# A change to a kernel

A Trainium2 kernel in raw Bass. Each change is traced through the code before it is run; then its result is given, and at the end why.

## The inputs

From the reference program:

~~~python
D_MODEL = 1024
BATCH = 1
SEQ = 256
DEPTH = 1
PLE_DIM = 256
MIX_WIDTH = D_MODEL
GDN_WIDTH = MIX_WIDTH // 2
HGRN_WIDTH = MIX_WIDTH - GDN_WIDTH
HEAD_DIM = 128
GDN_HEADS = GDN_WIDTH // HEAD_DIM
HGRN_HEADS = HGRN_WIDTH // HEAD_DIM
CONV_WIDTH = 4
GDN_CHUNK = 64
HGRN_CHUNK = 16
D_FF = 4 * D_MODEL
EPS = 1e-6
OFF_GDN_QKV = 0
OFF_GDN_Z = OFF_GDN_QKV + 3 * GDN_WIDTH
OFF_GDN_A = OFF_GDN_Z + GDN_WIDTH
OFF_GDN_B = OFF_GDN_A + GDN_HEADS
OFF_HG_F = OFF_GDN_B + GDN_HEADS
OFF_HG_I = OFF_HG_F + HGRN_WIDTH
OFF_HG_Q = OFF_HG_I + HGRN_WIDTH
OFF_HG_G = OFF_HG_Q + HGRN_WIDTH
IN_COLS = OFF_HG_G + HGRN_WIDTH
N_META = 16
D_MIX = D_MODEL
D_SC = D_MIX // 2
D_CF = D_MIX - D_SC
N_GROUPS_SC = 8
N_GROUPS_CF = 8
SC_WIDTH = 3
CF_WIDTH = 31
D_IN = 3 * D_SC + 2 * D_CF
PEER_HEADS = 8
PEER_N_KEYS = 128
PEER_N_EXPERTS = PEER_N_KEYS * PEER_N_KEYS
PEER_D_KEY = 256
PEER_D_HALF = PEER_D_KEY // 2
PEER_TOPK = 16
PEER_CHUNK = 256
_drawn_inputs = setup_inputs
def setup_inputs(seed=0):
    out = dict(first_inputs(seed))
    for name, value in second_inputs(seed + 1).items():
        if name != "x":
            out[name + "_2"] = value
    return out
def setup_inputs(seed=0):
    import zlib
    import numpy as np
    out = dict(_drawn_inputs(seed))
    spreads = {}
    factors = {'gdn_a_log': 3.465,
     'gdn_dt_bias': 7.044,
     'gdn_norm': 3.982,
     'hgrn_norm': 3.323,
     'post_mix_norm': 2.894,
     'pre_mlp_norm': 3.158,
     'post_mlp_norm': 9.367,
     'ple_norm': 17.365,
     'norm_mix_g_2': 3.244,
     'cf_conv_b_2': 10.276,
     'cf_ln_g_2': 26.144,
     'cf_ln_b_2': 25.012,
     'out_norm_g_sc_2': 29.18,
     'out_norm_g_cf_2': 25.795,
     'norm_ffn_g_2': 19.804,
     'final_norm_g_2': 8.018}
    for name, (base, spread) in spreads.items():
        noise = np.random.default_rng([zlib.crc32(name.encode()), seed]).standard_normal(out[name].shape)
        drawn = base * np.exp(spread * noise) if base else spread * noise
        out[name] = __import__('jax').numpy.asarray(drawn.astype(out[name].dtype))
    for name, factor in factors.items():
        out[name] = (out[name] * factor).astype(out[name].dtype)
    return out
~~~

## The kernel

This version passes the check below. Parts that the changes do not touch are left out, as marked.

~~~python
from contextlib import ExitStack
import concourse.bass as bass
from concourse import mybir
F32 = mybir.dt.float32
U32 = mybir.dt.uint32
F32R = mybir.dt.float32r
BF16 = mybir.dt.bfloat16
ALU = mybir.AluOpType
ACT = mybir.ActivationFunctionType
AX_X = mybir.AxisListType.X
P = 128
D = 1024
T = 256
NT = T // P
KD = D // P
HALF = 512
NH = 4
NC = NH * NT
META = 16
FF = 4096
EPS = 1e-6
SC_TAPS, CF_TAPS, GDN_TAPS = 3, 31, 4
NHH = 16
TOPK = 16
PEER_H = 8
N_KEYS = 128
LEVELS = 7
BIG = 1e30
LOWEST = -3.4028235e38
R = 4
S = 2
TILES_FQ = 8
TILES_QKV = 12
TILES_ZI = 8
TILES_G = 4
TILES_OUT = 8
MLP_ROUNDS = FF // P // 8
G_QKV = TILES_FQ
G_ZI = G_QKV + TILES_QKV
G_G = G_ZI + TILES_ZI
G_OUT = G_G + TILES_G
G_MLP = G_OUT + TILES_OUT
G_PLE = G_MLP + MLP_ROUNDS * 16
G_GATE = G_PLE + 2
G_IN2 = G_GATE + 8
G_OUT2 = G_IN2 + 20
G_WQ = G_OUT2 + 8
G_KEYS = G_WQ + 16
G_PEER = G_KEYS + 2
G_END = G_PEER + 2 * N_KEYS
PAD = 2
PEER_BODY = 4
G_V = G_PEER + N_KEYS
U_TOP = NHH * NT
U_SUMS = U_TOP + (PEER_H + 1) * NT
U_PICKED = 76
assert G_PEER % R == 0 and G_MLP % R == 0 and G_END % R == 0 and PEER_BODY % R == 0
COLS = {}
_at = 0
for _name, _n in (("pre_mix", 8), ("head_norm", 2), ("pre_mlp", 8), ("mix2", 8), ("ffn2", 8),
                  ("gdn_conv", 12 * GDN_TAPS), ("sc_conv", 4 * SC_TAPS), ("cf_conv", 4 * CF_TAPS),
# ... lines 62 to 64 left out
NCOLS = _at
C_IDENT, C_ONES, C_TRI, C_LAST = 0, 128, 256, 384
C_MASK = 512
C_MASKT = C_MASK + LEVELS * P
C_BIAS = C_MASKT + LEVELS * P
C_BIAST = C_BIAS + P
C_IOTA = C_BIAST + P
C_IOTA16 = C_IOTA + P
C_NEGHALF = C_IOTA16 + 16
C_EPS = C_NEGHALF + 16
NCONST = C_EPS + 1
def two_stack_kernel(nc, x_in, pT_in, consts_in, cols_in, rows_in, small_in, wab_in, meta_in,
                     stream_in, out):
    ctx = ExitStack()
    with ctx:
        def sb(name, shape, dt=F32):
            return ctx.enter_context(nc.sbuf_tensor(name, shape, dt))
        def sem(name):
            return ctx.enter_context(nc.semaphore(name))
        ARENA = 32768
        arena_at = (nc.sbuf_base + 31) // 32 * 32
        arena = sb("arena", [P, ARENA])
        ring = sb("ring", [P, R, D])
        w_hi = sb("w_hi", [P, S, D], F32R)
        w_lo = sb("w_lo", [P, S, D], F32R)
# ... lines 90 to 95 left out
        idxT = sb("idxT", [P, 3, T])
        hot1, hot2 = (consts[:, at:at + 1024].rearrange("p (a n e) -> p a n e", a=2, n=4)
                      for at in (C_TRI, C_TRI + 1024))
# ... lines 99 to 101 left out
        bank = [ctx.enter_context(nc.psum_tensor(f"bank{b}", [P, HALF], F32)) for b in range(8)]
# ... lines 103 to 117 left out
        def split_area(name, *shape):
            n = 1
            for x in shape:
                n *= x
            both = []
            taken[0] = (taken[0] + 7) // 8 * 8
            for part in ("hi", "lo"):
                t = nc.alloc_sbuf_tensor_at(f"{name}_{part}", [P, *shape], F32R, offset=arena_at + 4 * taken[0])
                area(n)
                both.append(t)
            return both
# ... lines 129 to 187 left out
        act_all = arena[:, :].rearrange("p (e t) -> p e t", t=T)
        u_free = 84
# ... lines 190 to 205 left out
        ones = consts[:, C_ONES:C_ONES + P]
        iota = consts[:, C_IOTA:C_IOTA + P]
# ... lines 208 to 214 left out
        def block_scale(n, k):
            if n == 1:
                return col("head_norm", k // NH)
            return col(block_cols[n], k) if block_cols[n] else 1.0
        def conv_c(blk, c):
            return conv[:, blk + c // 2, (c % 2) * P:(c % 2 + 1) * P]
        def pair(buf, m):
            return buf[:, 2 * m:2 * m + 2, :].rearrange("p t n -> p (t n)")
        def cc(buf, c):
            return buf[:, c:c + 1]
        def quad(buf, b):
            return buf[:, 4 * b:4 * b + 4, :]
        def bank4(b):
            return bank[b][:, :].rearrange("p (c n) -> p c n", c=4)
        def over(a, n):
            return a.unsqueeze(1).to_broadcast([P, n, a.shape[-1]])
        def spread(a, n):
            return a.unsqueeze(2).to_broadcast([P, a.shape[-1], n])
        def col(name, i):
            return cols[:, COLS[name] + i:COLS[name] + i + 1]
# ... lines 235 to 256 left out
        rstd = [mstat[:, 84:86], mstat[:, 86:88]]
        mss = mstat[:, 88:92]
        zeros = sb("zeros", [P, P // 2])
        slot_full = [sem(f"slot_full{s}") for s in range(R)]
        hi_done = sem("hi_done")
        lo_done = sem("lo_done")
        hi_used = sem("hi_used")
        tiles_done = sem("tiles_done")
# ... lines 265 to 310 left out
        pk_full, pk_out, hot1_ready, hot2_ready, g_full, w_out = (
            sem("pk_full"), sem("pk_out"), sem("hot1_ready"), sem("hot2_ready"), sem("g_full"), sem("w_out"))
        gel_out, wgt_out, peer_full = sem("gel_out"), sem("wgt_out"), sem("peer_full")
        wab_split, pT_high, pT_split = sem("wab_split"), sem("pT_high"), sem("pT_split")
        mid_step, wgt_step = sem("mid_step"), sem("wgt_step")
        dist2_ready, square2_ready = sem("dist2_ready"), sem("square2_ready")
        yT_high, yT_ready, qT_high = sem("yT_high"), sem("yT_ready"), sem("qT_high")
        Y_AT = [5, 6, 7, 8, 1, 2, 3, 4]
        block = ctx.enter_context(nc.Block())
        @block.sync
        def _(sp_eng):
            for s in range(R):
                sp_eng.dma_start(ring[:, s, :], stream_in[s]).then_inc(slot_full[s], 16)
            with sp_eng.Fori(1, G_END // R) as i:
                for s in range(R):
                    sp_eng.wait_ge(lo_done, i * R + (s - R + 1))
                    sp_eng.dma_start(ring[:, s, :], stream_in[bass.ds(i * R + s, 1), :, :].rearrange("a p n -> p (a n)"))\
                          .then_inc(slot_full[s], 16)
            for s in range(PAD):
                sp_eng.wait_ge(lo_done, G_END + s - R + 1)
                sp_eng.dma_start(ring[:, s, :], stream_in[G_END + s]).then_inc(slot_full[s], 16)
            sp_eng.wait_ge(normed_done, 2 * 6 + 2)
            sp_eng.dma_start(out.rearrange("b (t p) d -> p (b t) d", p=P), normed).then_inc(out_done, 16)
            sp_eng.wait_ge(out_done, 16)
        @block.tensor
        def _(pe):
            def tile(g):
                pe.wait_ge(hi_done, g + 1)
                return g % S, g + 1
            def product(o, a, b, first, last):
                nc.tensor.matmul(o, a[0], b[0], start=first, stop=False)
                nc.tensor.matmul(o, a[0], b[1], start=False, stop=False)
                return nc.tensor.matmul(o, a[1], b[0], start=False, stop=last)
            def cut(parts, o):
                return parts[0][:, o], parts[1][:, o]
            def hT_cut(k, o):
                return hT_hi[:, k, o], hT_lo[:, k, o]
            def hT_block(n, k):
                pe.wait_ge(tr_lo, KD * n + k + 1)
            def transposes(n):
                src = transposed[n]
                def block(k, t):
                    o = (k % 2) * T + t * P
                    return nc.tensor.transpose(bank[k // 2][:, o:o + P], src[:, t, k * P:(k + 1) * P], ident)
                pe.wait_ge(normed_done, 2 * n + 1)
                for k in range(KD):
                    block(k, 0)
                pe.wait_ge(normed_done, 2 * n + 2)
                for b in range(4):
                    block(2 * b, 1)
                    block(2 * b + 1, 1).then_inc(tr_full, 1)
# ... lines 362 to 377 left out
            def out_block(w, o, cols_of, stage=None):
                blocks = iter(range(KD))
                passes(w, [(o, hT_cut(k, cols_of), slice(k * P, (k + 1) * P), True, k == 0, k == KD - 1)
                           for k in range(KD)],
                       None if stage is None else lambda: hT_block(stage, next(blocks)))
            def row_tile(w, lhs_of, b0, first, last):
                passes(w, [(bank[b0 + 2 * t + c][:, :], lhs_of(t), slice(c * HALF, (c + 1) * HALF), False, first, last)
                           for t in range(NT) for c in range(2)])
            def rows_out(g0, n, lhs, b0=0, stage=None):
                for k in range(n):
                    w = tile(g0 + k)
                    if stage is not None:
                        hT_block(stage, k)
                    row_tile(w, lambda t: lhs(k, t), b0, k == 0, k == n - 1)
            def hT_lhs(k, t):
                return hT_cut(k, slice(t * P, (t + 1) * P))
# ... lines 394 to 399 left out
            def free_a(m):
                if m < 4:
                    pe.wait_ge(meta_out, 1)
                elif m - 4 < 8:
                    pe.wait_ge(fq_out, m - 3)
                else:
                    pe.wait_ge(conv_out, m - 4 - 8 + 1)
# ... lines 407 to 512 left out
            def heads(b, lhs, rhs_of):
                for hd in range(NH):
                    mm = nc.tensor.matmul(bank[b][:, hd * P:(hd + 1) * P], lhs(hd), rhs_of(hd), start=True, stop=True)
                return mm
            def hcol(buf):
                return lambda hd: buf[:, hd * P:(hd + 1) * P]
# ... lines 519 to 534 left out
            def open_sums(opening):
                for b in range(4):
                    mm = nc.tensor.matmul(bank[b][:, :], zb, zb.unsqueeze(1).to_broadcast([P, HALF // P, P]),
                                          start=opening, stop=not opening)
                return mm
# ... lines 540 to 562 left out
            def taken_in2(j):
                if j < 8:
                    pe.wait_ge(gg_out if j % 2 == 0 else u_out, j // 2 + 1)
                else:
                    pe.wait_ge((cg_out, m_out, bg_out)[(j - 8) % 3], (j - 8) // 3 + 1)
# ... lines 568 to 575 left out
            def column_sums(b, operand):
                for k in range(NH):
                    mm = nc.tensor.matmul(bank[b][:, 0:T], ones, operand[:, k, :], start=(k == 0), stop=(k == NH - 1))
                return mm
# ... lines 580 to 590 left out
            for m in range(NHH):
# ... lines 592 to 594 left out
                out_block(w, bank[4 + m % 4][:, 0:T], slice(0, T), 5 if m == 0 else None)
            pe.wait_ge(qT_out, NHH)
            for n in range(2):
                slot, low = tile(G_KEYS + n)
                pe.wait_ge(lo_done, low)
                for t in range(NT):
                    for q in range(8):
# ... lines 602 to 607 left out
                high.then_inc(hi_used, 1)
                mm.then_inc(tiles_done, 1)
            pe.wait_ge(sc_out, 8)
            with pe.Fori(0, N_KEYS // PEER_BODY) as i:
                for j in range(PEER_BODY):
                    g = G_PEER + j
                    pe.wait_ge(hi_done, i * PEER_BODY + (g + 1))
                    pe.wait_ge(gel_out, i * PEER_BODY + j + 1)
                    out_block((g % S, i * PEER_BODY + (g + 1)), bank[4 + j][:, 0:T], slice(0, T))
            pe.wait_ge(picked_done, NT)
            for j in range(3):
                for t in range(NT):
                    mm = nc.tensor.transpose(bank[j][:, t * P:(t + 1) * P], picked[:, t, j, :], ident)
            mm.then_inc(pk_full, 1)
            pe.sem_inc(g_full, 2)
            pe.wait_ge(pk_out, 1)
            with pe.Fori(0, T // 8) as i:
                for half in range(2):
                    pe.wait_ge(hot1_ready, i * 2 + half + 1)
                    pe.wait_ge(hot2_ready, i * 2 + half + 1)
                    pe.wait_ge(w_out, i * 2 + half + 1)
                    for n in range(4):
                        mm = nc.tensor.matmul(bank[half][:, n * P:(n + 1) * P], hot2[:, half, n, :],
                                              hot1[:, half, n, :], start=True, stop=True)
                    mm.then_inc(g_full, 1)
            pe.wait_ge(w_out, 2 + T // 4)
            open_sums(True)
            with pe.Fori(0, N_KEYS // PEER_BODY) as i:
                for j in range(PEER_BODY):
                    g = G_V + j
                    pe.wait_ge(hi_done, i * PEER_BODY + (g + 1))
                    pe.wait_ge(wgt_out, i * PEER_BODY + j + 1)
                    row_tile((g % S, i * PEER_BODY + (g + 1)),
# ... lines 641 to 644 left out
        def _(act):
            steps = [0]
            def link(ins):
                ins.then_inc(act_step, 1)
                steps[0] += 1
                act.wait_ge(act_step, steps[0])
            def squares(n, halves, updates=None):
                if n:
                    act.wait_ge(ssq_done, 4 * n)
                for q, a in enumerate(halves):
                    if updates and q % 2 == 0:
                        act.wait_ge(added, updates - 1 + q // 2)
                    nc.scalar.activation(normed[:, q // 2, (q % 2) * HALF:(q % 2 + 1) * HALF], a, ACT.Square,
                                         accum_out=ssq[n % 2][:, q:q + 1]).then_inc(ssq_done, 1)
            def his(g0, n):
                for g in range(g0, g0 + n):
                    hi(g + S)
            def halves(buf):
                return [buf[:, t, c * HALF:(c + 1) * HALF] for t in range(NT) for c in range(2)]
            def blocks_out(n):
                for k in range(KD):
                    if k % 2 == 0:
                        act.wait_ge(tr_full, 4 * n + k // 2 + 1)
                    src = bank[k // 2][:, (k % 2) * T:(k % 2 + 1) * T]
                    nc.scalar.activation(hT_hi[:, k, hT_at[n]:hT_at[n] + T], src, ACT.Copy, scale=block_scale(n, k))\
                        .then_inc(tr_hi, 1)
            def hi(g, round_=0, per=0):
                act.wait_ge(slot_full[g % R], round_ * (16 * per // R) + 16 * (g // R + 1))
                if g >= S:
                    act.wait_ge(hi_used, round_ * per + (g - S + 1))
                    act.wait_ge(lo_done, round_ * per + (g - S + 1))
                nc.scalar.activation(w_hi[:, g % S, :], ring[:, g % R, :], ACT.Copy).then_inc(hi_done, 1)
# ... lines 677 to 704 left out
            def conv_silu(m):
                act.wait_ge(conv_out, m + 1)
                nc.scalar.activation(conv[:, m, :], conv[:, m, :], ACT.Silu).then_inc(silu_out, 1)
# ... lines 708 to 845 left out
            for m in range(NHH):
                his(G_WQ + m, 1)
                act.wait_ge(tiles_done, G_WQ + m + 1)
                nc.scalar.activation(qT_hi[:, m, :], bank[4 + m % 4][:, 0:T], ACT.Copy).then_inc(qT_high, 1)
            his(G_KEYS, 2)
            act.wait_ge(tiles_done, G_KEYS + 2)
            for b in range(8):
                nc.scalar.activation(scores[:, 4 * b:4 * b + 4, :], bank4(b), ACT.Copy)\
                    .then_inc(sc_out, 1)
            def gelu_rounds(first, last):
                with act.Fori(first, last) as i:
                    for j in range(PEER_BODY):
                        g = G_PEER + j
                        hi(g + S, i, PEER_BODY)
                        act.wait_ge(tiles_done, i * PEER_BODY + (g + 1))
                        nc.scalar.activation(act_all[:, bass.ds(i * PEER_BODY + j, 1), :].rearrange("p a t -> p (a t)"),
                                             bank[4 + j][:, 0:T], ACT.Gelu_apprx_tanh).then_inc(gel_out, 1)
            gelu_rounds(0, U_SUMS // PEER_BODY + 1)
            act.wait_ge(gate_in, 1)
            nc.scalar.activation(top, topx, ACT.Exp).then_inc(gate_exp, 1)
            gelu_rounds(U_SUMS // PEER_BODY + 1, u_free // PEER_BODY)
            act.wait_ge(picked_done, NT)
            gelu_rounds(u_free // PEER_BODY, N_KEYS // PEER_BODY)
            with act.Fori(0, T // 8) as i:
                for half in range(2):
                    rows_e2 = hot2[:, half, :, :].rearrange("p n e -> p (n e)")
                    act.wait_ge(dist2_ready, i * 2 + half + 1)
                    nc.scalar.activation(rows_e2, rows_e2, ACT.Square).then_inc(square2_ready, 1)
                    act.wait_ge(square2_ready, i * 2 + half + 1)
                    nc.scalar.activation(rows_e2, rows_e2, ACT.Relu, scale=-1.0, bias=ones[:, 0:1]).then_inc(hot2_ready, 1)
            def wgt_high(j, at):
                nc.scalar.activation(wgt_hi[:, j % 2, :], act_all[:, at, :], ACT.Copy).then_inc(wgt_step, 1)
            act.wait_ge(w_out, 2 + T // 4)
            wgt_high(0, 0)
            wgt_high(1, 1)
            with act.Fori(0, N_KEYS // PEER_BODY - 1) as i:
                for j in range(PEER_BODY):
                    hi(G_V + j + S, i, PEER_BODY)
                    act.wait_ge(tiles_done, i * PEER_BODY + (G_V + j + 1))
                    nc.scalar.activation(wgt_hi[:, j % 2, :],
                                         act_all[:, bass.ds(i * PEER_BODY + (j + 2), 1), :].rearrange("p a t -> p (a t)"),
                                         ACT.Copy).then_inc(wgt_step, 1)
            for n in range(N_KEYS - PEER_BODY, N_KEYS):
                hi(G_V + n + S)
                if n + 2 < N_KEYS:
                    act.wait_ge(tiles_done, G_V + n + 1)
                    wgt_high(n, n + 2)
            act.wait_ge(peer_full, 1)
# ... lines 894 to 897 left out
        def _(pool):
            steps = [0]
            def link(ins):
                ins.then_inc(pool_step, 1)
                steps[0] += 1
                pool.wait_ge(pool_step, steps[0])
            def inv_rms(n):
                pool.wait_ge(ssq_done, 4 * (n + 1))
                q = ssq[n % 2].rearrange("p (t c) -> p t c", t=NT)
                link(nc.gpsimd.tensor_tensor(ms[n % 2], q[:, :, 0], q[:, :, 1], ALU.add))
                link(nc.gpsimd.tensor_scalar(ms[n % 2], ms[n % 2], 1.0 / D, EPS, ALU.mult, ALU.add))
                nc.gpsimd.tensor_tensor(rstd[n % 2], ms[n % 2], neghalf[:, 0:NT], ALU.pow).then_inc(rstd_done, 1)
            pool.wait_ge(front_in, 80)
            inv_rms(0)
            pool.wait_ge(meta_sq, 1)
            link(nc.gpsimd.tensor_scalar(mss[0:META, 1:2], mss[0:META, 0:1], 1.0 / D, EPS, ALU.mult, ALU.add))
            nc.gpsimd.tensor_tensor(mss[0:META, 2:3], mss[0:META, 1:2], neghalf[0:META, 0:1], ALU.pow)\
                .then_inc(meta_rstd, 1)
            for l in range(1, LEVELS + 1):
                pool.wait_ge(att_out, l + 1)
                pool.wait_ge(att_sum, l)
                nc.gpsimd.tensor_tensor(attT, attT, atmp[:, l % 2, :, :], ALU.add).then_inc(att_sum, 1)
            pool.wait_ge(nsum_out, 1)
            nc.gpsimd.tensor_tensor(rqk, rqk, neghalf, ALU.pow).then_inc(rqk_done, 1)
            with pool.Fori(0, LEVELS) as i:
                pool.wait_ge(kk_out, 1)
                pool.wait_ge(decays, 2)
                pool.wait_ge(t_out, i * 2 + 1)
                nc.gpsimd.tensor_tensor(lvl, lmat, consts[:, bass.ds(i * P + C_MASK, P)].unsqueeze(1).to_broadcast([P, NC, P]),
                                        ALU.mult).then_inc(lvl_ready, 1)
            pool.wait_ge(hsum_done, 1)
            link(nc.gpsimd.tensor_scalar(hsum, hsum, 1.0 / P, EPS, ALU.mult, ALU.add))
            nc.gpsimd.tensor_tensor(hr, hsum, neghalf, ALU.pow).then_inc(hr_done, 1)
            for n in range(1, 6):
                inv_rms(n)
            pool.wait_ge(lo_done, G_IN2 + 8 + S)
            for g in range(G_IN2 + 8 + S, G_OUT2 + S):
                pool.wait_ge(hi_done, g + 1)
                pool.wait_ge(tiles_done, g - S + 1)
                nc.gpsimd.tensor_tensor(w_lo[:, g % S, :], ring[:, g % R, :], w_hi[:, g % S, :].bitcast(F32),
                                        ALU.subtract).then_inc(lo_done, 1)
            inv_rms(6)
            pool.wait_ge(pk_out, 1)
            with pool.Fori(0, T // 8) as i:
                for half in range(2):
                    pool.wait_ge(g_full, i * 2 + half + 1)
                    nc.gpsimd.tensor_tensor(hot2[:, half, :, :], over(iota, 4),
                                            spread(idxT[:, 1, bass.ds(i * 8 + 4 * half, 4)], P), ALU.subtract)\
                        .then_inc(dist2_ready, 1)
            inv_rms(7)
        @block.vector
        def _(dve):
            steps = [0]
            def link(ins):
                ins.then_inc(dve_step, 1)
                steps[0] += 1
                dve.wait_ge(dve_step, steps[0])
            def normalise(n, stage):
                dve.wait_ge(rstd_done, n + 1)
                for t in range(NT):
                    nc.vector.tensor_scalar(normed[:, t, :], h[:, t, :], rstd[n % 2][:, t:t + 1], None, ALU.mult)\
                        .then_inc(normed_done, 1)
            def blocks_out(n):
                for k in range(KD):
                    if k % 2 == 0:
                        dve.wait_ge(tr_hi, KD * n + k + 2)
                    src = bank[k // 2][:, (k % 2) * T:(k % 2 + 1) * T]
                    o = slice(hT_at[n], hT_at[n] + T)
                    nc.vector.scalar_tensor_tensor(hT_lo[:, k, o], src, block_scale(n, k), hT_hi[:, k, o].bitcast(F32),
                                                   ALU.mult, ALU.subtract).then_inc(tr_lo, 1)
            def lo(g, round_=0, per=0):
                dve.wait_ge(hi_done, round_ * per + (g + 1))
                if g >= S:
                    dve.wait_ge(tiles_done, round_ * per + (g - S + 1))
                nc.vector.tensor_tensor(w_lo[:, g % S, :], ring[:, g % R, :], w_hi[:, g % S, :].bitcast(F32),
                                        ALU.subtract).then_inc(lo_done, 1)
            def los(g0, n):
                for g in range(g0, g0 + n):
                    lo(g + S)
            def scaled_rows(n, b0, row, dst):
                dve.wait_ge(rstd_done, n + 1)
                for t in range(NT):
                    for c in range(2):
                        o = slice(c * HALF, (c + 1) * HALF)
                        ins = nc.vector.scalar_tensor_tensor(dst[:, t, o], bank[b0 + 2 * t + c][:, :],
                                                             rstd[n % 2][:, t:t + 1], rows[:, row, o], ALU.mult, ALU.mult)
                        ins.then_inc(scaled_out, 1)
                dve.wait_ge(scaled_out, 4 * {1: 1, 3: 2, 4: 3}[n])
            def add_rows(src):
                for t in range(NT):
                    nc.vector.tensor_tensor(h[:, t, :], h[:, t, :], src[:, t, :], ALU.add).then_inc(added, 1)
# ... lines 989 to 1272 left out
            for j, (acc, gain, at) in enumerate(((cfacc, "on_cf", 4), (scacc, "on_sc", 0))):
# ... lines 1274 to 1279 left out
                for b in range(NH):
                    dve.wait_ge(yT_high, NH * j + b + 1)
                    nc.vector.tensor_tensor(yT_lo[:, at + b, :], yT[:, at + b, :], yT_hi[:, at + b, :].bitcast(F32),
                                            ALU.subtract).then_inc(yT_ready, 1)
            dve.wait_ge(lo_done, G_OUT2 + S)
            los(G_OUT2, 8)
            dve.wait_ge(tiles_done, G_OUT2 + 8)
            for t in range(NT):
                for c in range(2):
# ... lines 1289 to 1294 left out
            for m in range(NHH):
                los(G_WQ + m, 1)
                dve.wait_ge(qT_high, m + 1)
                nc.vector.tensor_tensor(qT_lo[:, m, :], bank[4 + m % 4][:, 0:T], qT_hi[:, m, :].bitcast(F32),
                                        ALU.subtract).then_inc(qT_out, 1)
            los(G_KEYS, 2)
            def top16(values, work, out_vals, out_idx):
                link(nc.vector.max(out_vals[:, 0:8], values))
                nc.vector.max_index(out_idx[:, 0:8].bitcast(U32), out_vals[:, 0:8], values)
                link(nc.vector.match_replace(work, out_vals[:, 0:8], values, LOWEST))
                link(nc.vector.max(out_vals[:, 8:16], work))
                link(nc.vector.max_index(out_idx[:, 8:16].bitcast(U32), out_vals[:, 8:16], work))
            def row(buf, at):
                return buf[:, bass.ds(at, 1), :].rearrange("p a n -> p (a n)")
            for n in range(U_TOP):
                dve.wait_ge(sc_out, n // 4 + 1)
                lo(G_PEER + n + S)
                top16(scores[:, n, :], scores2, vals[:, n, :], idx[:, n, :])
            link(nc.vector.tensor_copy(idxf.rearrange("p t h k -> p (t h k)"),
                                       idx.rearrange("p n k -> p (n k)").bitcast(U32)))
            u = G_PEER + U_TOP
            for t in range(NT):
                lo(u + S)
                two = vals[:, t * NHH:(t + 1) * NHH, :].rearrange("p (h two) k -> p h two k", two=2)
                v1 = two[:, :, 0, :].unsqueeze(3).to_broadcast([P, PEER_H, TOPK, TOPK])
                v2 = two[:, :, 1, :].unsqueeze(2).to_broadcast([P, PEER_H, TOPK, TOPK])
                link(nc.vector.tensor_tensor(cand.rearrange("p h (a b) -> p h a b", a=TOPK), v1, v2, ALU.add))
                for hd in range(PEER_H):
                    lo(u + 1 + hd + S)
                    top16(cand[:, hd, :], cand2, top[:, t, hd, :], pos[:, t, hd, :])
                u += 1 + PEER_H
            nc.vector.tensor_tensor(topx, top, top[:, :, :, 0:1].to_broadcast([P, NT, PEER_H, TOPK]), ALU.subtract)\
                .then_inc(gate_in, 1)
            for t in range(NT):
                for j, (op, arg) in enumerate(((ALU.logical_shift_right, 4), (ALU.bitwise_and, 15))):
                    link(nc.vector.tensor_scalar(posh.bitcast(U32), pos[:, t, :, :].rearrange("p h k -> p (h k)").bitcast(U32),
                                                 arg, None, op))
                    link(nc.vector.tensor_copy(posf.rearrange("p h k -> p (h k)"), posh.bitcast(U32)))
                    key = idxf[:, t, :, :].rearrange("p (h two) k -> p h two k", two=2)[:, :, j, :]
                    for half in range(2):
                        hs = slice(half * PEER_H // 2, (half + 1) * PEER_H // 2)
                        shape = [P, PEER_H // 2, TOPK, TOPK]
                        lo(u + S)
                        link(nc.vector.tensor_tensor(eq[:, hs, :, :], posf[:, hs, :].unsqueeze(3).to_broadcast(shape),
                                                     iota16.unsqueeze(1).unsqueeze(1).to_broadcast(shape), ALU.is_equal))
                        lo(u + 1 + S)
                        link(nc.vector.tensor_tensor(eq[:, hs, :, :], eq[:, hs, :, :],
                                                     key[:, hs, :].unsqueeze(2).to_broadcast(shape), ALU.mult))
                        lo(u + 2 + S)
                        nc.vector.tensor_reduce(picked[:, t, j, half * P // 2:(half + 1) * P // 2],
                                                eq[:, hs, :, :].rearrange("p h k n -> p (h k) n"), axis=AX_X, op=ALU.add)
                        u += 3
            dve.wait_ge(gate_exp, 1)
            for t in range(NT):
                lo(u + S)
                link(nc.vector.tensor_reduce(gsum[:, t, :], top[:, t, :, :], axis=AX_X, op=ALU.add))
                link(nc.vector.reciprocal(grec[:, t, :], gsum[:, t, :]))
                nc.vector.tensor_tensor(picked[:, t, 2, :].rearrange("p (h k) -> p h k", h=PEER_H), top[:, t, :, :],
                                        spread(grec[:, t, :], TOPK), ALU.mult).then_inc(picked_done, 1)
                u += 1
            assert u == G_PEER + U_PICKED and U_PICKED % PEER_BODY == 0
            with dve.Fori(U_PICKED // PEER_BODY, N_KEYS // PEER_BODY) as i:
                for j in range(PEER_BODY):
                    lo(G_PEER + j + S, i, PEER_BODY)
            dve.wait_ge(pk_full, 1)
            for j in range(3):
                link(nc.vector.tensor_copy(idxT[:, j, :], bank[j][:, 0:T]))
            dve.sem_inc(pk_out, 1)
            def hot1_rows(half, at):
                for n in range(4):
                    tok = bass.ds(at + n, 1)
                    ins = nc.vector.tensor_scalar(hot1[:, half, n, :], iota, idxT[:, 0, tok], idxT[:, 2, tok],
                                                  ALU.is_equal, ALU.mult)
                ins.then_inc(hot1_ready, 1)
            def gated(half, at, g):
                dve.wait_ge(g_full, g + 3)
                four = act_all[:, :, bass.ds(at, 4)]
                nc.vector.tensor_tensor(four, four, bank[half][:, :].rearrange("p (n e) -> p e n", n=4), ALU.mult)\
                    .then_inc(w_out, 1)
            dve.wait_ge(gel_out, 4 + N_KEYS)
            dve.sem_inc(w_out, 2)
            hot1_rows(0, 0)
            with dve.Fori(0, T // 8 - 1) as i:
                for half in range(2):
                    hot1_rows(1 - half, i * 8 + 4 * (half + 1))
                    gated(half, i * 8 + 4 * half, i * 2 + half)
            hot1_rows(1, T - 4)
            gated(0, T - 8, T // 4 - 2)
            gated(1, T - 4, T // 4 - 1)
            def wgt_low(j, at, n):
                dve.wait_ge(wgt_step, n + 1)
                nc.vector.tensor_tensor(wgt_lo[:, j % 2, :], at, wgt_hi[:, j % 2, :].bitcast(F32), ALU.subtract)\
                    .then_inc(wgt_out, 1)
            dve.wait_ge(w_out, 2 + T // 4)
            wgt_low(0, act_all[:, 0, :], 0)
            wgt_low(1, act_all[:, 1, :], 1)
            with dve.Fori(0, N_KEYS // PEER_BODY - 1) as i:
# ... lines 1392 to 1429 left out
    def feature_blocks(w):
        return w.reshape(KD, P, -1, P).transpose(2, 1, 0, 3).reshape(-1, P, D)
    def per_feature(v):
        return v.reshape(-1, P).T
    w_in, w_in2 = a["w_in"][0], a["w_in_2"][0]
    o = {"qkv": 0, "z": 1536, "a": 2048, "f": 2056, "i": 2568, "q": 3080, "g": 3592}
    def part(name, n=HALF):
        return w_in[:, o[name]:o[name] + n]
# ... lines 1438 to 1461 left out
    def taps(w):
        return w.reshape(w.shape[0], -1, P).transpose(2, 1, 0).reshape(P, -1)
# ... lines 1464 to 1481 left out
def kernel(**inputs):
# ... lines 1483 to 1487 left out
    for name, v in _layout(np, {k: np.asarray(v) for k, v in inputs.items()}).items():
        v = np.ascontiguousarray(v)
        arrays[f"in_{name}"] = v
        args.append(nc.dram_tensor(f"in_{name}", v.shape, F32, kind="ExternalInput").ap())
    out = nc.dram_tensor("out_h", (1, T, D), F32, kind="ExternalOutput").ap()
# ... lines 1493 to 1496 left out
~~~

## The check

Each version is built for the chip and then run in the instruction-level simulator with its race detector on. The run must end, and the outputs must be finite and agree with the reference within bounds. A version can fail by a data race, a semaphore race, a deadlock, NaN or inf, wrong values, a read of memory that it has not written, or a refusal by the build. The simulator fills memory that was never written with NaN and refuses most reads of bytes that still belong to an earlier tile.

## Change 1, to the kernel above

~~~diff
--- before.py
+++ after.py
@@ -51,10 +51,13 @@
 PAD = 2
 PEER_BODY = 4
 G_V = G_PEER + N_KEYS
-U_TOP = NHH * NT
-U_SUMS = U_TOP + (PEER_H + 1) * NT
-U_PICKED = 76
+ROUTED = 56
+U_EXP = 44
+GROUPS = T // 4
+PAIRED = ROUTED + 2
+TAIL = PAIRED + GROUPS
 assert G_PEER % R == 0 and G_MLP % R == 0 and G_END % R == 0 and PEER_BODY % R == 0
+assert ROUTED % PEER_BODY == 0 and U_EXP % PEER_BODY == 0 and TAIL <= N_KEYS
 COLS = {}
 _at = 0
 for _name, _n in (("pre_mix", 8), ("head_norm", 2), ("pre_mlp", 8), ("mix2", 8), ("ffn2", 8),
@@ -257,6 +260,7 @@
         rstd = [mstat[:, 84:86], mstat[:, 86:88]]
         mss = mstat[:, 88:92]
         zeros = sb("zeros", [P, P // 2])
+        gel = sb("gel", [P, 2, T])
         slot_full = [sem(f"slot_full{s}") for s in range(R)]
         hi_done = sem("hi_done")
         lo_done = sem("lo_done")
@@ -311,9 +315,9 @@
         pk_full, pk_out, hot1_ready, hot2_ready, g_full, w_out = (
             sem("pk_full"), sem("pk_out"), sem("hot1_ready"), sem("hot2_ready"), sem("g_full"), sem("w_out"))
         gel_out, wgt_out, peer_full = sem("gel_out"), sem("wgt_out"), sem("peer_full")
+        hot1_eq, late_out = sem("hot1_eq"), sem("late_out")
         wab_split, pT_high, pT_split = sem("wab_split"), sem("pT_high"), sem("pT_split")
         mid_step, wgt_step = sem("mid_step"), sem("wgt_step")
-        dist2_ready, square2_ready = sem("dist2_ready"), sem("square2_ready")
         yT_high, yT_ready, qT_high = sem("yT_high"), sem("yT_ready"), sem("qT_high")
         Y_AT = [5, 6, 7, 8, 1, 2, 3, 4]
         block = ctx.enter_context(nc.Block())
@@ -608,7 +612,7 @@
                 high.then_inc(hi_used, 1)
                 mm.then_inc(tiles_done, 1)
             pe.wait_ge(sc_out, 8)
-            with pe.Fori(0, N_KEYS // PEER_BODY) as i:
+            with pe.Fori(0, ROUTED // PEER_BODY) as i:
                 for j in range(PEER_BODY):
                     g = G_PEER + j
                     pe.wait_ge(hi_done, i * PEER_BODY + (g + 1))
@@ -619,18 +623,30 @@
                 for t in range(NT):
                     mm = nc.tensor.transpose(bank[j][:, t * P:(t + 1) * P], picked[:, t, j, :], ident)
             mm.then_inc(pk_full, 1)
-            pe.sem_inc(g_full, 2)
-            pe.wait_ge(pk_out, 1)
-            with pe.Fori(0, T // 8) as i:
-                for half in range(2):
-                    pe.wait_ge(hot1_ready, i * 2 + half + 1)
-                    pe.wait_ge(hot2_ready, i * 2 + half + 1)
-                    pe.wait_ge(w_out, i * 2 + half + 1)
-                    for n in range(4):
-                        mm = nc.tensor.matmul(bank[half][:, n * P:(n + 1) * P], hot2[:, half, n, :],
-                                              hot1[:, half, n, :], start=True, stop=True)
-                    mm.then_inc(g_full, 1)
-            pe.wait_ge(w_out, 2 + T // 4)
+            def expert_tile(e):
+                w = tile(G_PEER + e)
+                pe.wait_ge(gel_out, e + 1)
+                out_block(w, bank[4 + e % 4][:, 0:T], slice(0, T))
+            def gate_group(s):
+                half = s % 2
+                pe.wait_ge(hot1_ready, s + 1)
+                pe.wait_ge(hot2_ready, s + 1)
+                if s >= 2:
+                    pe.wait_ge(w_out, s - 1)
+                else:
+                    pe.wait_ge(pk_out, 1)
+                for n in range(4):
+                    mm = nc.tensor.matmul(bank[half][:, n * P:(n + 1) * P], hot2[:, half, n, :],
+                                          hot1[:, half, n, :], start=True, stop=True)
+                mm.then_inc(g_full, 1)
+            for e in range(ROUTED, PAIRED):
+                expert_tile(e)
+            for s in range(GROUPS):
+                expert_tile(PAIRED + s)
+                gate_group(s)
+            for e in range(TAIL, N_KEYS):
+                expert_tile(e)
+            pe.wait_ge(w_out, GROUPS)
             open_sums(True)
             with pe.Fori(0, N_KEYS // PEER_BODY) as i:
                 for j in range(PEER_BODY):
@@ -860,24 +876,34 @@
                         act.wait_ge(tiles_done, i * PEER_BODY + (g + 1))
                         nc.scalar.activation(act_all[:, bass.ds(i * PEER_BODY + j, 1), :].rearrange("p a t -> p (a t)"),
                                              bank[4 + j][:, 0:T], ACT.Gelu_apprx_tanh).then_inc(gel_out, 1)
-            gelu_rounds(0, U_SUMS // PEER_BODY + 1)
+            gelu_rounds(0, U_EXP // PEER_BODY)
             act.wait_ge(gate_in, 1)
             nc.scalar.activation(top, topx, ACT.Exp).then_inc(gate_exp, 1)
-            gelu_rounds(U_SUMS // PEER_BODY + 1, u_free // PEER_BODY)
+            gelu_rounds(U_EXP // PEER_BODY, ROUTED // PEER_BODY)
             act.wait_ge(picked_done, NT)
-            gelu_rounds(u_free // PEER_BODY, N_KEYS // PEER_BODY)
-            with act.Fori(0, T // 8) as i:
-                for half in range(2):
-                    rows_e2 = hot2[:, half, :, :].rearrange("p n e -> p (n e)")
-                    act.wait_ge(dist2_ready, i * 2 + half + 1)
-                    nc.scalar.activation(rows_e2, rows_e2, ACT.Square).then_inc(square2_ready, 1)
-                    act.wait_ge(square2_ready, i * 2 + half + 1)
-                    nc.scalar.activation(rows_e2, rows_e2, ACT.Relu, scale=-1.0, bias=ones[:, 0:1]).then_inc(hot2_ready, 1)
+            def gelu_split(e, gated):
+                hi(G_PEER + e + S)
+                act.wait_ge(tiles_done, G_PEER + e + 1)
+                src = bank[4 + e % 4]
+                if gated:
+                    if e >= PAIRED + 2:
+                        act.wait_ge(late_out, e - PAIRED - 1)
+                    ins = nc.scalar.activation(gel[:, e % 2, 0:gated], src[:, 0:gated], ACT.Gelu_apprx_tanh)
+                if gated < T:
+                    ins = nc.scalar.activation(act_all[:, e, gated:T], src[:, gated:T], ACT.Gelu_apprx_tanh)
+                ins.then_inc(gel_out, 1)
+            for e in range(ROUTED, PAIRED):
+                gelu_split(e, 0)
+            for s in range(GROUPS):
+                gelu_split(PAIRED + s, 4 * s + 4)
+            for e in range(TAIL, N_KEYS):
+                gelu_split(e, T)
             def wgt_high(j, at):
                 nc.scalar.activation(wgt_hi[:, j % 2, :], act_all[:, at, :], ACT.Copy).then_inc(wgt_step, 1)
-            act.wait_ge(w_out, 2 + T // 4)
+            act.wait_ge(w_out, GROUPS)
             wgt_high(0, 0)
             wgt_high(1, 1)
+            act.wait_ge(late_out, N_KEYS - PAIRED)
             with act.Fori(0, N_KEYS // PEER_BODY - 1) as i:
                 for j in range(PEER_BODY):
                     hi(G_V + j + S, i, PEER_BODY)
@@ -937,13 +963,37 @@
                 nc.gpsimd.tensor_tensor(w_lo[:, g % S, :], ring[:, g % R, :], w_hi[:, g % S, :].bitcast(F32),
                                         ALU.subtract).then_inc(lo_done, 1)
             inv_rms(6)
-            pool.wait_ge(pk_out, 1)
-            with pool.Fori(0, T // 8) as i:
-                for half in range(2):
-                    pool.wait_ge(g_full, i * 2 + half + 1)
-                    nc.gpsimd.tensor_tensor(hot2[:, half, :, :], over(iota, 4),
-                                            spread(idxT[:, 1, bass.ds(i * 8 + 4 * half, 4)], P), ALU.subtract)\
-                        .then_inc(dist2_ready, 1)
+            def lo_at(g, round_=0):
+                pool.wait_ge(hi_done, round_ * PEER_BODY + (g + 1))
+                pool.wait_ge(tiles_done, round_ * PEER_BODY + (g - S + 1))
+                nc.gpsimd.tensor_tensor(w_lo[:, g % S, :], ring[:, g % R, :], w_hi[:, g % S, :].bitcast(F32),
+                                        ALU.subtract).then_inc(lo_done, 1)
+            pool.wait_ge(lo_done, G_PEER + S)
+            with pool.Fori(0, ROUTED // PEER_BODY) as i:
+                for j in range(PEER_BODY):
+                    if (j + S) % PEER_BODY == PEER_BODY - 1:
+                        pool.wait_ge(lo_done, i * PEER_BODY + (G_PEER + j + S + 1))
+                    else:
+                        lo_at(G_PEER + j + S, i)
+            def lo_after(e):
+                g = G_PEER + e + S
+                if g % PEER_BODY == PEER_BODY - 1:
+                    pool.wait_ge(lo_done, g + 1)
+                else:
+                    lo_at(g)
+            def gate_rows(s):
+                pool.wait_ge(hot1_eq, s + 1)
+                nc.gpsimd.tensor_tensor(hot1[:, s % 2, :, :], hot1[:, s % 2, :, :],
+                                        spread(idxT[:, 2, 4 * s:4 * s + 4], P), ALU.mult).then_inc(hot1_ready, 1)
+            for e in range(ROUTED, PAIRED):
+                lo_after(e)
+            gate_rows(0)
+            for s in range(GROUPS):
+                if s + 1 < GROUPS:
+                    gate_rows(s + 1)
+                lo_after(PAIRED + s)
+            for e in range(TAIL, N_KEYS):
+                lo_after(e)
             inv_rms(7)
         @block.vector
         def _(dve):
@@ -1306,23 +1356,27 @@
                 link(nc.vector.max_index(out_idx[:, 8:16].bitcast(U32), out_vals[:, 8:16], work))
             def row(buf, at):
                 return buf[:, bass.ds(at, 1), :].rearrange("p a n -> p (a n)")
-            for n in range(U_TOP):
+            fourths = iter(range(G_PEER + PEER_BODY - 1, G_PEER + ROUTED + S, PEER_BODY))
+            def fourth_lo():
+                g = next(fourths)
+                dve.wait_ge(lo_done, g)
+                lo(g)
+            for n in range(NHH * NT):
                 dve.wait_ge(sc_out, n // 4 + 1)
-                lo(G_PEER + n + S)
+                if n % 5 == 4:
+                    fourth_lo()
                 top16(scores[:, n, :], scores2, vals[:, n, :], idx[:, n, :])
             link(nc.vector.tensor_copy(idxf.rearrange("p t h k -> p (t h k)"),
                                        idx.rearrange("p n k -> p (n k)").bitcast(U32)))
-            u = G_PEER + U_TOP
             for t in range(NT):
-                lo(u + S)
                 two = vals[:, t * NHH:(t + 1) * NHH, :].rearrange("p (h two) k -> p h two k", two=2)
                 v1 = two[:, :, 0, :].unsqueeze(3).to_broadcast([P, PEER_H, TOPK, TOPK])
                 v2 = two[:, :, 1, :].unsqueeze(2).to_broadcast([P, PEER_H, TOPK, TOPK])
                 link(nc.vector.tensor_tensor(cand.rearrange("p h (a b) -> p h a b", a=TOPK), v1, v2, ALU.add))
                 for hd in range(PEER_H):
-                    lo(u + 1 + hd + S)
+                    if hd % 4 == 1:
+                        fourth_lo()
                     top16(cand[:, hd, :], cand2, top[:, t, hd, :], pos[:, t, hd, :])
-                u += 1 + PEER_H
             nc.vector.tensor_tensor(topx, top, top[:, :, :, 0:1].to_broadcast([P, NT, PEER_H, TOPK]), ALU.subtract)\
                 .then_inc(gate_in, 1)
             for t in range(NT):
@@ -1331,61 +1385,76 @@
                                                  arg, None, op))
                     link(nc.vector.tensor_copy(posf.rearrange("p h k -> p (h k)"), posh.bitcast(U32)))
                     key = idxf[:, t, :, :].rearrange("p (h two) k -> p h two k", two=2)[:, :, j, :]
+                    if j == 0:
+                        fourth_lo()
                     for half in range(2):
                         hs = slice(half * PEER_H // 2, (half + 1) * PEER_H // 2)
                         shape = [P, PEER_H // 2, TOPK, TOPK]
-                        lo(u + S)
                         link(nc.vector.tensor_tensor(eq[:, hs, :, :], posf[:, hs, :].unsqueeze(3).to_broadcast(shape),
                                                      iota16.unsqueeze(1).unsqueeze(1).to_broadcast(shape), ALU.is_equal))
-                        lo(u + 1 + S)
                         link(nc.vector.tensor_tensor(eq[:, hs, :, :], eq[:, hs, :, :],
                                                      key[:, hs, :].unsqueeze(2).to_broadcast(shape), ALU.mult))
-                        lo(u + 2 + S)
                         nc.vector.tensor_reduce(picked[:, t, j, half * P // 2:(half + 1) * P // 2],
                                                 eq[:, hs, :, :].rearrange("p h k n -> p (h k) n"), axis=AX_X, op=ALU.add)
-                        u += 3
             dve.wait_ge(gate_exp, 1)
             for t in range(NT):
-                lo(u + S)
                 link(nc.vector.tensor_reduce(gsum[:, t, :], top[:, t, :, :], axis=AX_X, op=ALU.add))
                 link(nc.vector.reciprocal(grec[:, t, :], gsum[:, t, :]))
                 nc.vector.tensor_tensor(picked[:, t, 2, :].rearrange("p (h k) -> p h k", h=PEER_H), top[:, t, :, :],
                                         spread(grec[:, t, :], TOPK), ALU.mult).then_inc(picked_done, 1)
-                u += 1
-            assert u == G_PEER + U_PICKED and U_PICKED % PEER_BODY == 0
-            with dve.Fori(U_PICKED // PEER_BODY, N_KEYS // PEER_BODY) as i:
-                for j in range(PEER_BODY):
-                    lo(G_PEER + j + S, i, PEER_BODY)
+            for _ in range(G_PEER + PEER_BODY - 1, G_PEER + ROUTED + S, PEER_BODY):
+                g = next(fourths, None)
+                if g is not None:
+                    dve.wait_ge(lo_done, g)
+                    lo(g)
+            iota_bank = bank[3][:, 0:P]
+            nc.vector.tensor_copy(iota_bank, iota)
             dve.wait_ge(pk_full, 1)
             for j in range(3):
                 link(nc.vector.tensor_copy(idxT[:, j, :], bank[j][:, 0:T]))
             dve.sem_inc(pk_out, 1)
-            def hot1_rows(half, at):
-                for n in range(4):
-                    tok = bass.ds(at + n, 1)
-                    ins = nc.vector.tensor_scalar(hot1[:, half, n, :], iota, idxT[:, 0, tok], idxT[:, 2, tok],
-                                                  ALU.is_equal, ALU.mult)
-                ins.then_inc(hot1_ready, 1)
-            def gated(half, at, g):
-                dve.wait_ge(g_full, g + 3)
-                four = act_all[:, :, bass.ds(at, 4)]
-                nc.vector.tensor_tensor(four, four, bank[half][:, :].rearrange("p (n e) -> p e n", n=4), ALU.mult)\
-                    .then_inc(w_out, 1)
-            dve.wait_ge(gel_out, 4 + N_KEYS)
-            dve.sem_inc(w_out, 2)
-            hot1_rows(0, 0)
-            with dve.Fori(0, T // 8 - 1) as i:
-                for half in range(2):
-                    hot1_rows(1 - half, i * 8 + 4 * (half + 1))
-                    gated(half, i * 8 + 4 * half, i * 2 + half)
-            hot1_rows(1, T - 4)
-            gated(0, T - 8, T // 4 - 2)
-            gated(1, T - 4, T // 4 - 1)
+            def hot_rows(s):
+                half, tok = s % 2, slice(4 * s, 4 * s + 4)
+                if s >= 2:
+                    dve.wait_ge(g_full, s - 1)
+                nc.vector.tensor_tensor(hot1[:, half, :, :], over(iota_bank, 4), spread(idxT[:, 0, tok], P), ALU.is_equal)\
+                    .then_inc(hot1_eq, 1)
+                nc.vector.tensor_tensor(hot2[:, half, :, :], over(iota_bank, 4), spread(idxT[:, 1, tok], P), ALU.is_equal)\
+                    .then_inc(hot2_ready, 1)
+            def gated(s):
+                to, n = PAIRED + s, slice(4 * s, 4 * s + 4)
+                got = bank[s % 2][:, :].rearrange("p (n e) -> p e n", n=4)
+                dve.wait_ge(g_full, s + 1)
+                dve.wait_ge(gel_out, 4 + to)
+                nc.vector.tensor_tensor(act_all[:, 0:to, n], act_all[:, 0:to, n], got[:, 0:to, :], ALU.mult)
+                nc.vector.tensor_copy(act_all[:, to:, n], got[:, to:, :]).then_inc(w_out, 1)
+            def late(e, groups):
+                dve.wait_ge(gel_out, 4 + e + 1)
+                dve.wait_ge(w_out, groups)
+                nc.vector.tensor_tensor(act_all[:, e, 0:4 * groups], act_all[:, e, 0:4 * groups],
+                                        gel[:, e % 2, 0:4 * groups], ALU.mult).then_inc(late_out, 1)
+                fourth_after(e)
+            def fourth_after(e):
+                g = G_PEER + e + S
+                if g % PEER_BODY == PEER_BODY - 1:
+                    dve.wait_ge(lo_done, g)
+                    lo(g)
+            for e in range(ROUTED, PAIRED):
+                fourth_after(e)
+            hot_rows(0)
+            for s in range(GROUPS):
+                if s + 1 < GROUPS:
+                    hot_rows(s + 1)
+                gated(s)
+                late(PAIRED + s, s + 1)
+            for e in range(TAIL, N_KEYS):
+                late(e, GROUPS)
+            dve.wait_ge(lo_done, G_V + S)
             def wgt_low(j, at, n):
                 dve.wait_ge(wgt_step, n + 1)
                 nc.vector.tensor_tensor(wgt_lo[:, j % 2, :], at, wgt_hi[:, j % 2, :].bitcast(F32), ALU.subtract)\
                     .then_inc(wgt_out, 1)
-            dve.wait_ge(w_out, 2 + T // 4)
+            dve.wait_ge(w_out, GROUPS)
             wgt_low(0, act_all[:, 0, :], 0)
             wgt_low(1, act_all[:, 1, :], 1)
             with dve.Fori(0, N_KEYS // PEER_BODY - 1) as i:
~~~

### Trace

1. The diff, hunk by hunk.
 - Constants: ROUTED=56, U_EXP=44, GROUPS=64, PAIRED=58, TAIL=122. The `U_*` constants go.
 - `gel` [P,2,T] is added (2 KiB per partition). `hot1_eq` and `late_out` replace `dist2_ready` and `square2_ready`.
 - PE: the expert loop shrinks to 56 tiles. Then come picked transposes, tiles 56-57, 64 pairs of expert tile and gate group (banks 0/1), and tiles 122-127.
 - ACT: Exp moves to tile 44. `gelu_split` writes part to `gel` and part to `act_all`.
 - Pool: lo tiles with g%4≠3, plus a multiply on `hot1`.
 - DVE: lo tiles with g%4=3, the iota copied to bank 3, `hot_rows`, `gated`, `late`.

2. Constants. G_QKV=8, G_ZI=20, G_G=28, G_OUT=32, G_MLP=40, G_PLE=104, G_GATE=106, G_IN2=114, G_OUT2=134, G_WQ=142, G_KEYS=158, G_PEER=160, G_V=288, G_END=416. 56, 44 and 160 divide by 4, and 122<=128, so the new asserts hold. Tile numbers below are relative to G_PEER.

3. Do two incrementers make `lo_done` ambiguous? `los(G_KEYS, 2)` leaves it at tile 2, for which Pool waits: `pool.wait_ge(lo_done, G_PEER + S)`. Pool j=0 does tile 2. At j=1 it waits for tile 3's count, and j=2,3 do tiles 4,5. DVE's `fourth_lo` takes 3,7,..., each after `dve.wait_ge(lo_done, g)`. Neither engine increments until the other's previous turn has landed. At e=127 Pool does tile 129, and `dve.wait_ge(lo_done, G_V + S)` hands the count back to DVE. Values are unambiguous throughout.

4. Does the iterator run dry? `fourths` is 3..55 step 4, so 14 entries. n%5==4 gives 6 (n=4,9,14,19,24,29), hd 1 and 5 give 4, j==0 gives 2: 12. The later loop uses `next(fourths, None)` and takes 51 and 55. It fits exactly.

5. Deadlock around Exp? ACT's first stretch ends at e=43, where `hi(g + S)` is tile 45 and needs lo of tiles 0..43. Before `gate_in` DVE has done ten, up to 39. So ACT can stall on tile 43 without having reached Exp. DVE increments `gate_in`, then takes 43 at t=0, j=0. That needs hi of 43, issued at e=41. ACT then finishes, passes `gate_in`, runs Exp and goes on to e=45, which makes hi of 47. DVE's next turn, tile 47 at t=1, waits on exactly that. Tiles 51 and 55 follow `gate_exp` and `picked_done`; ACT reaches them without `picked_done`, whose wait stands after the 56 tiles. No cycle.

6. Deadlock at the joint? PE issues the picked transposes and tiles 56, 57 with no wait on `pk_out`. Pool does 58 at e=56 and waits for 59 at e=57. DVE takes 59 in `fourth_after(57)`, which needs hi of 59 from `gelu_split(57, 0)` and PE tile 57. PE tile 57 needs lo of 57, done in Pool's Fori. All of it precedes `hot_rows(0)`. Closed.

7. Steady state, s=0. DVE: `hot_rows(0)`, `hot_rows(1)`. Pool: `gate_rows(0)`, `gate_rows(1)`, lo of 60. PE: tile 58, group 0 (g_full 1), tile 59, group 1. `gated(0)` needs g_full 1 and gel_out 62, meaning Gelu through 57, with the four preliminary counts that the former `4 + N_KEYS` also carries. `late(58, 1)` needs Gelu of 58.

 At s=3 DVE runs `hot_rows(4)` (g_full 3), `gated(3)` (PE tile 61, whose lo Pool made at s=1), then `late(61, 4)` and lo of 63. Pool's s=3 runs `gate_rows(4)`, whose `hot1_eq` already stands ahead of `gated(3)`, then waits for 63. PE tile 63 is first wanted at s=5.

 In general PE's tile 58+s needs a lo made at step s-2, and group s needs `w_out` s-1, from `gated(s-2)`. ACT's wait `late_out >= s-1` is `late(56+s)`. Every edge points backward. At s=63 no `hot_rows(64)` is issued and Pool skips likewise. Tail tiles 122-127 have only lo, Gelu and late. No cycle.

8. Which writer owns each `act_all` element? For e=58+s', ACT puts tokens [0,4s'+4) into `gel` and the rest into row e. `gated(s)` multiplies rows below 58+s and copies gates into rows from 58+s, tokens 4s..4s+3. For row e, groups s<=s' therefore copy gates, later multiplied by `gel` in `late(e, s'+1)`. Groups s>s' multiply a Gelu value already there because `gel_out >= 4 + to`. At s'=0: tokens 0-3 gates, 4-255 Gelu. At s'=32 the split is at 132. At s'=63, gated=256, so the second ACT instruction is skipped and its increment sits on the first. Rows 122-127 are all gate until `late(e, 64)`. Every product is formed once.

 Can the early copy race with ACT on later rows? ACT writes row 58+s' only from token 4s'+4. A copy reaching that row has s<=s', ending at 4s+3. The bytes are disjoint.

9. `gel` reuse: tile e waits `late_out >= e-59`, the completion of `late(e-2)` on the same slot. e=60 waits 1, which is `late(58)`. First reads follow `gel_out`. With two ACT instructions, the increment on the second covers the first; the Trainium skill's engine page states ScalarE is strict FIFO.

10. `hot1` and `hot2`: `hot_rows(s)` waits g_full s-1, so group s-2 has been read. Pool's in-place multiply follows `hot1_eq`; PE waits both `hot1_ready` (now Pool's) and `hot2_ready`. The region is consts 256..2303, short of iota at 2560. `idxT` is complete before `pk_out` by the `link` waits, and Pool reaches it through `hot1_eq`. The former square and Relu of distance give the same one-hot as `is_equal`, and the gate factor is now Pool's multiply.

11. PSUM. Bank 3 receives iota after DVE has seen `sc_out` 8; PE reuses it only from `open_sums` on, after `w_out` 64, which follows the last `hot_rows`. The copy is separated from its reads by three linked DVE instructions, so the same-engine stale read that the Trainium skill's VectorE page warns of is closed. Groups use banks 0/1, expert tiles 4-7, so no shared bank. s<2 waits `pk_out`, covering the index copies out of banks 0-2. Each DVE instruction has one PSUM tensor input; Pool's operands are all SBUF.

12. Same-engine reads on DVE: `late` waits `w_out`, set by the second `gated` instruction. The weight pass reads late rows only after `wgt_step` 3 and up, which ACT issues after `late_out` 70 = 64+6. Rows 0 and 1 need only `w_out` 64. ACT reaches `wgt_high` after Gelu of 127, so no expert tile still runs.

13. Arena aliasing: routing-time Gelu stops at row 55, below `u_free = 84`; later rows come after `picked_done`. `picked` survives the passing code's full set of Gelu writes, so it does not lie under those rows.

14. Space: 2 KiB more. Some of the other allocations are left out, so the total cannot be formed. This remains open. Removed names could appear only in lines not printed.

15. Weighing. No fault is found. The riskiest new access is the gate copy `act_all[:, to:, n]` beside ACT's row writes, closed by `act_all[:, e, gated:T]` starting at 4s'+4. Residual risk is SBUF room for `gel` and the builder. The forecast is a pass.

Verdict before the run: it passes the check (chance of passing: 81 in 100).

### Result

The version passed the check. It also gave the right result on a Trainium2 chip.

## Why change 1 passed

A near version deadlocked:

~~~text
DeadlockException: Deadlock detected!
simulate(): machine quiescent with 5 timeline(s) still parked — deadlock:
  Core 0: PL waits for DVE, DVE waits for PE, PE waits for PL.
  The program has branches, so an instruction said to be still to come may never run.
  Core 0: PL is stuck at I-7731 (EventSemaphore, just before kernel.py:986): lo_done (Sem105) is 219 and must be >= 220. DVE I-9962 (TensorTensor, kernel.py:1022) would add 1, but comes 27 instructions after I-9923, where DVE is stuck; 77 more instructions would add to it.
[cut]
~~~

From that version to this one:

~~~diff
--- before.py
+++ after.py
@@ -1434,8 +1434,12 @@
                 nc.vector.tensor_tensor(act_all[:, e, 0:4 * groups], act_all[:, e, 0:4 * groups],
                                         gel[:, e % 2, 0:4 * groups], ALU.mult).then_inc(late_out, 1)
+                fourth_after(e)
+            def fourth_after(e):
                 g = G_PEER + e + S
                 if g % PEER_BODY == PEER_BODY - 1:
                     dve.wait_ge(lo_done, g)
                     lo(g)
+            for e in range(ROUTED, PAIRED):
+                fourth_after(e)
             hot_rows(0)
             for s in range(GROUPS):
~~~

The easiest place to break is the joint at tile 219 (59 counted from `G_PEER` = 160). The `lo` tiles are split: Pool makes those with g % 4 other than 3, and DVE the rest. DVE's `fourths` ends at 215, since `range(G_PEER + PEER_BODY - 1, G_PEER + ROUTED + S, PEER_BODY)` stops below 218. Pool's `lo_after(57)` reaches g = 219 and waits `lo_done` >= 220, before `gate_rows(0)`. In this version `for e in range(ROUTED, PAIRED): fourth_after(e)` makes DVE produce 219 at e = 57, ahead of `hot_rows(0)`.

The near version called the fourth tile only inside `late`, whose first e is 58 (g = 220) and whose first g % 4 == 3 is 223 at e = 61. Tile 219 had no maker. The message shows it: Pool stuck with `lo_done` 219, needing 220.

Likely the rest is: no `gate_rows(0)`, so PE's first `gate_group` waits `hot1_ready`, and DVE's `gated(0)` waits `g_full`. The message prints DVE waits for PE, PE for PL, without those names. Its I-9962 is likely the 223 tile, which waits 223 itself.

The rule, from the code and the message: every in-order tile needs one maker placed before the first wait that depends on it.

The trace in hindsight. The forecast was right. Step 6 decided it: it put tile 59 in `fourth_after(57)` ahead of `hot_rows(0)`, the exact line the near version lacks. No step that the forecast rests on is false; step 11's "Each DVE instruction has one PSUM tensor input" should read at most one, since `late` and `lo` have none. Recounted: `fourths` has 14 entries, 12 placed and 51 and 55 after; tile 219 lies just past its end. Step 14 left SBUF room for `gel` open; the pass settles that and the removed names. Step 12 rests partly on the weight loop, and step 13 on the arena layout, both partly left out; step 13's `picked` claim is an inference. Step 9's cover of the first ScalarE instruction rests on FIFO order; the simulator pass says nothing of the chip, though the chip run gave the right result.

To carry over. When one in-order sequence of counted tiles is split between two engines by residue, list the maker of every tile across the joint between phases, and check that it stands before the waits that its consumers make.
